# A change to a kernel

A Trainium2 kernel in raw Bass. Each change is traced through the code before it is run; then its result is given, and at the end why.

## The inputs

From the reference program:

~~~python
D_MODEL = 1024
BATCH = 1
SEQ = 256
DEPTH = 2
HEAD_DIM = 64
HEADS_A = 8
HEADS_B = 8
HEADS_C = 8
WIDTH = HEADS_A * HEAD_DIM
N_BRANCH = 3
ROPE_DIM = HEAD_DIM // 4
ROPE_THETA = 500000.0
MOBA_BLOCK = 256
MOBA_TOPK = 3
MOBA_Q_CHUNK = 32
IDX_HEADS = 8
IDX_DIM = 64
DSA_TOPK_MAX = 256
Q_BLOCK = 128
RMS_EPS = 1e-6
SECTION_SIZES = (
    WIDTH, WIDTH, WIDTH, WIDTH,
    WIDTH, WIDTH, WIDTH, WIDTH,
    WIDTH, WIDTH, WIDTH, WIDTH,
    IDX_HEADS * IDX_DIM, IDX_DIM, IDX_HEADS,
    HEADS_C,
    N_BRANCH * D_MODEL,
)
D_IN = sum(SECTION_SIZES)
SPLIT_POINTS = tuple(int(v) for v in np.cumsum(SECTION_SIZES)[:-1])
CTX_LEN = 256
GRID_W = 64
D_FF = 2816
N_MOD = 9
EPS = 1e-6
ROPE_BASE = 10000.0
MLA_HEADS = 8
MLA_NOPE = 64
MLA_ROPE = 32
MLA_V = 64
MLA_Q_LORA = 384
MLA_KV_LORA = 256
CONV_CH = 512
CONV_WIDTH = 31
GQA_HEADS = 8
GQA_KV_HEADS = 2
NA_HEADS = 8
WIN_H = 8
WIN_W = 16
EVEN_KV_COLS = MLA_KV_LORA + MLA_ROPE
EVEN_CONV_OFF = EVEN_KV_COLS + MLA_Q_LORA
def setup_inputs(seed=0):
    out = dict(first_inputs(seed))
    for name, value in second_inputs(seed + 1).items():
        if name != "x":
            out[name + "_2"] = value
    return out
def setup_inputs(seed=0):
    import zlib
    import numpy as np
    out = dict(_drawn_inputs(seed))
    spreads = {}
    factors = {'norm_gain': 3.953,
     'l0_mod_b_2': 3.499,
     'l0_ffn1_norm_2': 8.0,
     'l0_mix_norm_2': 8.0,
     'l0_mla_q_norm_2': 8.0,
     'l0_mla_w_uq_2': 3.094,
     'l0_mla_kv_norm_2': 8.0,
     'l0_mla_q_gain_2': 8.0,
     'l0_mla_k_gain_2': 8.0,
     'l0_conv_glu_b_2': 28.393,
     'l0_conv_dw_b_2': 27.893,
     'l0_conv_ln_g_2': 36.499,
     'l0_conv_ln_b_2': 41.616,
     'l0_ffn2_norm_2': 8.0,
     'l1_mod_b_2': 4.111,
     'l1_ffn1_norm_2': 8.0,
     'l1_mix_norm_2': 8.0,
     'l1_gqa_q_gain_2': 8.0,
     'l1_gqa_k_gain_2': 21.458,
     'l1_na_q_gain_2': 8.0,
     'l1_na_k_gain_2': 23.554,
     'l1_na_rpb_2': 64.0,
     'l1_ffn2_norm_2': 32.73}
    for name, (base, spread) in spreads.items():
        noise = np.random.default_rng([zlib.crc32(name.encode()), seed]).standard_normal(out[name].shape)
        drawn = base * np.exp(spread * noise) if base else spread * noise
        out[name] = __import__('jax').numpy.asarray(drawn.astype(out[name].dtype))
    for name, factor in factors.items():
        out[name] = (out[name] * factor).astype(out[name].dtype)
    return out
~~~

## The kernel

This version passes the check below. Parts that the changes do not touch are left out, as marked.

~~~python
from contextlib import ExitStack, contextmanager
import numpy as np
import concourse.bass as bass
from concourse import mybir
from concourse.alu_op_type import AluOpType as ALU
ACT = mybir.ActivationFunctionType
F32 = mybir.dt.float32
F32R = mybir.dt.float32r
BF16 = mybir.dt.bfloat16
AX_X = mybir.AxisListType.X
P = 128
D = 1024
KD = D // P
SEQ = 256
# ... lines 15 to 26 left out
MT = N_MOD * KD
# ... lines 28 to 36 left out
BANKS = 8
ROTATING = 6
BANK = 512
PARTS = 4
LAG = 3
GROUPS = 4
GW = P // GROUPS
PIECES = 2 * KH + KD
UNITS = {"b1.0.att": 12, "b1.1.att": 12, "b2.0.att": 12, "b2.1.att": 16}
CAUSAL = P + SEQ
CONV_ORDER = (3, 0, 2, 1)
PE_CONV, DVE_CONV = CONV_ORDER[0:2], CONV_ORDER[2:4]
QUADS = (TAPS + 3) // 4
REACH = SEQ + 4 * (QUADS - 1)
MOD_CHUNKS = [(l, m) for l in range(2) for m in range(MT // 2)]
# ... lines 52 to 58 stand in the diff
        return [0] * 6 + [2] * 12 + [0] * 4 + [0, 0, 4, 0, 4, 0, 4, 4] + [2] * 20 + [0, 0] + [0, 0, 4, 0, 4, 0, 4, 4]
    return [0] * 6 + [2] * 14 + [0, 0] + [0, 0, 0, 0, 4, 0, 4, 0] + [2] * 18 + [0] * 4 + [0, 0, 4, 0, 0, 4, 0, 0]
def mod_starts(nm):
    ops, out = 0, []
    for i, n in enumerate(mod_steps(nm)):
        out.append(sum((ops + a) % MOD_OPS == 0 for a in range(n)))
        ops += n
# ... lines 66 to 78 left out
def fillers(nm):
    steps = UNITS[nm] + 3
    out = [[] for _ in range(steps)]
    if nm.startswith("b1"):
        l = int(nm[3])
        for j in range(12):
            out[j + 1].append(("merge", l, j))
    elif nm == "b2.0.att":
        for at, kind in ((0, "mean"), (1, "center"), (2, "square"), (3, "var"), (4, "invert"), (5, "scale")):
            out[at].append((kind, 0, 0))
        for i, at in enumerate((6, 7, 8, 9)):
            out[at].append(("tanh", 0, i))
        for i, at in enumerate((7, 8, 9, 10)):
            out[at].append(("gate", 0, i))
        for piece, at in enumerate((5, 6, 12, 13)):
            out[at].append(("part", 0, piece))
    if nm.startswith("b1"):
        for c in range(1, 14):
            out[c].append(("split", l, c))
    if nm == "b2.1.att":
        for piece, at in enumerate((6, 7, 16, 17)):
            out[at].append(("part", 1, piece))
    return out
def weight_plan():
    plan = []
    chunks = iter(MOD_CHUNKS)
    def mods(n):
        plan.extend((f"mod{next(chunks)[0]}", 1, KD * 256) for _ in range(n))
    def fill(nm):
        for kind, l, _ in sum(fillers(nm), []):
            if kind == "merge":
                plan.append((f"b1.{l}.merge", 1, KD * 256))
    def ffn(nm):
        starts = mod_starts(nm)
        plan.extend([(f"{nm}_first", 1, KD * 256), (f"{nm}_second", 1, KD * 256)])
        mods(sum(starts[0:PARTS]))
        for half in range(2):
            at = PIECES * half
            for i in range(0 if half else PARTS, 2 * KH, 2):
                mods(starts[at + i] + starts[at + i + 1])
                plan.append((f"{nm}_in{half}", 1, KD * 256))
            for i in range(2 * KH, PIECES):
                mods(starts[at + i])
                plan.append((f"{nm}_out{half}", 1, KH * P))
    for l in range(2):
        starts = mod_starts(f"b1.{l}")
        for br in range(2):
# ... lines 126 to 133 stand in the diff
        plan += [(f"b1.{l}.branch", 6, KW * 512), (f"b1.{l}.out", 4, KD * 256)]
    for l in range(2):
        ffn(f"b2.{l}.ffn1")
        if l == 0:
            plan += [("b2.0.in", 5, KD * 256), ("b2.0.taps", 1, len(PE_CONV) * QUADS * P), ("b2.0.in", 2, KD * 256),
                     ("b2.0.uq", 2, 3 * 384), ("b2.0.ukv", 1, 2 * 1024)]
        else:
            plan += [("b2.1.in", 9, KD * 256)]
        fill(f"b2.{l}.att")
        plan += [(f"b2.{l}.out", 4, KD * 256)]
        ffn(f"b2.{l}.ffn2")
    assert next(chunks, None) is None
    return plan
# ... lines 147 to 150 left out
    at, out = 0, {}
# ... lines 152 to 155 left out
CONST, N_CONST = columns([
    ("ident", P), ("ones", GW), ("eps", 1), ("eps2", 1), ("one", 1), ("pick1", 2 * GW - 1), ("pick2", 2 * GW - 2), ("pick4", 2 * GW - 4),
    ("lora_scale", 1), ("heads_scale", 1), ("causal", CAUSAL),
    ("rot_half", P), ("cos_part", 512), ("sin_part", 512), ("upto", 512)])
LATE, _ = columns([("rot_pair", P), ("cos64", 256), ("sin64", 256), ("cos32", 256), ("sin32", 256), ("window", 512)])
# ... lines 161 to 170 left out
SEMAPHORES = (
# ... lines 172 to 174 left out
    "shifted", "squared", "summed", "tap_added", "tap_multiplied", "cleared", "normalised")
class Book:
    def __init__(self, before=None):
        self.before = before
        self.labels, self.strides, self.turns, self.banks = {}, {}, {}, {}
class Engine:
    def __init__(self, book, sems):
        self.book, self.sems = book, sems
# ... lines 183 to 185 left out
    def step(self, sem, label=None):
        n = self.count[sem.name] = self.count.get(sem.name, 0) + 1
        self.last = (sem.name, n, self.loop_name)
        for name in (label, self.next_label):
            if name is not None:
                assert name not in self.book.labels, name
                self.book.labels[name] = self.last
        self.next_label = None
        if self.loop_name is None:
            return n
        return self.turn * self.stride(self.loop_name, sem.name) + n
    def name_last(self, label):
        self.book.labels[label] = self.last
    def name_next(self, label):
        self.next_label = label
    def stride(self, loop, sem):
        return self.book.before.strides[loop, sem] if self.book.before else 1
    def at(self, label, shift=0, it=None):
        sem, n, loop = self.book.before.labels[label]
        if loop is None:
            return self.sems[sem], n
        stride = self.stride(loop, sem)
        if it is None and loop == self.loop_name:
            return self.sems[sem], self.turn * stride + (n + shift * stride)
        return self.sems[sem], n + (self.book.before.turns[loop] - 1 if it is None else it) * stride
    def new(self, label, shift=0, it=None):
        if self.book.before is None:
            return False
        sem, n, loop = self.book.before.labels[label]
        if self.loop_name is not None:
            return loop == self.loop_name or self.seen.get(sem, 0) < n
        value = self.at(label, shift, it)[1]
        if self.seen.get(sem, 0) >= value:
            return False
        self.seen[sem] = value
        return True
    @contextmanager
    def loop(self, engine, name, turns, first=0):
        before = dict(self.count)
# ... lines 225 to 228 left out
        self.book.turns[name] = turns
        for sem, n in self.count.items():
            stride = n - before.get(sem, 0)
            self.book.strides[name, sem] = stride
# ... lines 233 to 235 left out
def program(nc, book, weights, d_const, d_late, d_param, d_cond, d_x, d_ctx, d_bias, d_out):
    plan = weight_plan()
# ... lines 238 to 248 left out
    with ExitStack() as ctx:
        def sb(name, shape):
            return ctx.enter_context(nc.sbuf_tensor(name, shape, F32))
# ... lines 252 to 273 left out
        rs = sb("rs", [P, BANK])
        stat = sb("stat", [P, 4, 12])
        cond = sb("cond", [P, 2, D])
        products = ctx.enter_context(nc.sbuf_tensor("products", [P, D], BF16))
        mods = sb("mods", [P, 2, MT, 2])
# ... lines 279 to 281 left out
        psum = ctx.enter_context(nc.psum_tensor("psum", [P, BANKS, BANK], F32))
        sems = {n: ctx.enter_context(nc.semaphore(n)) for n in SEMAPHORES}
        (attended, combined, copied, exponentiated, piece_multiplied, gated,
         hidden_written, weights_rounded, weights_split, ffn_added, mixer_added, modulated, multiplied, normed,
         partnered, probs_ready, projected, rooted, roped, scales_prepared,
         shifted, squared, summed, tap_added, tap_multiplied, cleared, normalised) = sems.values()
# ... lines 288 to 298 left out
        def C(name):
            at, n = CONST[name] if name in CONST else (SHARED + LATE[name][0], LATE[name][1])
            return cst[:, at:at + n]
# ... lines 302 to 307 left out
            def take(self, *shape, area=0):
                n = int(np.prod(shape))
                v = slab[:, self.at[area]:self.at[area] + n]
                self.at[area] += n
                assert self.at[area] <= AREAS[area][1], (area, self.at)
                if len(shape) == 2:
                    v = v.rearrange("p (a b) -> p a b", a=shape[0])
                if len(shape) == 3:
                    v = v.rearrange("p (a b c) -> p a b c", a=shape[0], b=shape[1])
                return v
# ... lines 318 to 366 left out
        s2.at[0] = y_at
# ... lines 368 to 471 left out
        NORM_N = {nm: SEQ if nm in ("b1.0", "b1.1", "b2.1.n2") else TOK for nm in BEFORE}
# ... lines 473 to 515 left out
        def piece_number(nm, half, i=0):
            return piece_of[start[f"{nm}_first"][0]] + half * PIECES + i
        def tile_number(nm, half, t=0):
# ... lines 519 to 556 left out
        def _(sp):
            E = Engine(book, sems)
# ... lines 559 to 562 left out
            for c, s in enumerate(stage_of):
# ... lines 564 to 571 left out
                if c in ROTARY_AT:
                    l, m = ROTARY_AT[c]
                    copied_label, _, view = rotary_tile(l, m)
# ... lines 575 to 580 left out
                    if E.new(before if before == "partners.zero" else before + "'"):
                        sp.wait_ge(*E.at(before if before == "partners.zero" else before + "'"))
# ... lines 583 to 620 left out
        def _(pe):
            E = Engine(book, sems)
            state = dict(c=0, bank=0, o=0, rotating=BANKS)
            occupant = {}
            def take(label, rotating=None, fixed=None):
                rotating = rotating or state["rotating"]
                b = state["bank"] % rotating if fixed is None else fixed
                if fixed is None:
                    state["bank"] = (b + 1) % rotating
                if b in occupant:
                    if E.new(occupant[b] + "'"):
                        pe.wait_ge(*E.at(occupant[b] + "'"))
                occupant[b] = label
                book.banks[label] = b
                return psum[:, b, :]
# ... lines 636 to 642 left out
            def product(out, lhsT, rhs, k, n):
                return nc.tensor.matmul(out, lhsT, rhs, start=(k == 0), stop=(k == n - 1))
# ... lines 645 to 728 left out
            def tokens3(nm, c, lhs, halves, toks, first=0, close=True):
# ... lines 730 to 733 left out
                pe.wait_ge(weights_split, piece_of[c] + halves[-1] + 1)
# ... lines 735 to 780 left out
            def tokens(nm, c, w, cols, a, b, lhs, ntok, first=0, close=True):
                n = b - a
                per = BANK // n
                wv = w[:, 0:len(lhs) * cols].rearrange("p (k n) -> p k n", n=cols)
                for t in range(ntok):
# ... lines 786 to 788 left out
                    for k, (r, lab) in enumerate(lhs):
# ... lines 790 to 792 left out
                        mm = product(acc[:, n * (t % per):n * (t % per) + n], r[:, P * t:P * t + P], wv[:, k, a:b], k, len(lhs))
# ... lines 794 to 800 left out
            def half_sums(acc, k, h, start=True, stop=True, at=0):
                per = SEQ // GROUPS
                for j in range(GROUPS):
                    off = SEQ * h + per * j
                    mm = nc.tensor.matmul(acc[GW * j:GW * j + GW, at:at + per], C("ones"), squares[:, k % 4, off:off + per],
                                          start=(k == 0 and start), stop=(k == KD - 1 and stop))
                return mm
            def norm_sums(nm, some):
                halves = NORM_N[nm] // SEQ
                if some[0] == 0:
                    state["sum"] = [take(f"{nm}.sum.{h}") for h in range(halves)]
                for k in some:
                    if E.new(f"{nm}.sq{k}"):
                        pe.wait_ge(*E.at(f"{nm}.sq{k}"))
                    for h in range(halves):
                        mm = half_sums(state["sum"][h], k, h)
                    mm.then_inc(summed, 1)
                    E.step(summed, f"{nm}.c{k}")
            def last_sums(nm, h):
                if E.new(f"{nm}.sq{KD - 1}.{h}"):
                    pe.wait_ge(*E.at(f"{nm}.sq{KD - 1}.{h}"))
                half_sums(state["sum"][h], KD - 1, h).then_inc(summed, 1)
                E.step(summed, f"{nm}.c{KD - 1}.{h}")
            def norm_banks(nm, sums):
                after = nm.replace(".n", ".ffn")
                if after in FFNS:
                    first = [(piece_number(after, 0) + i) % BANKS for i in (0, 1, 2, 3, 7)]
                else:
                    rotating = 7 if nm in ("b2.0.nm", "b2.1.nm") else state["rotating"]
                    first = [state["bank"] % rotating]
                    while len(first) < PARTS * NORM_N[nm] // BANK:
# ... lines 832 to 839 stand in the diff
                    mm = product(acc[:, SEQ * h + per * j:SEQ * h + per * j + per], row, rs[:, at:at + per], 0, 1)
                mm.then_inc(summed, 1)
                E.step(summed, label)
            def norm(nm, summed_before=0):
# ... lines 844 to 855 stand in the diff
                if E.new(f"context.sq{k}"):
                    pe.wait_ge(*E.at(f"context.sq{k}"))
                half_sums(state["context"], k, 0).then_inc(summed, 1)
                E.step(summed, f"context.c{k}")
                if k == KD - 1:
                    E.name_last("context.sum")
            def joint_sums(some):
                if some[0] == 0:
                    state["sum"] = take("joint.sum")
                for k in some:
                    if E.new(f"joint.sq{k}"):
                        pe.wait_ge(*E.at(f"joint.sq{k}"))
                    half_sums(state["sum"], k, 0, stop=False)
# ... lines 869 to 882 stand in the diff
            def rotate(nm, view, mat, ready, N):
                acc = take(nm)
                if E.new(ready):
                    pe.wait_ge(*E.at(ready))
                rows = view.shape[0]
                product(acc[0:rows, 0:N], C(mat)[0:rows, 0:rows], view, 0, 1).then_inc(partnered, 1)
                E.step(partnered, nm)
            def convolve(n, wv, chunk=None):
                acc = take(f"b2.0.conv.pe{n}", fixed=6).rearrange("p (a s) -> p a s", a=2)
                pe.wait_ge(s_shift[n], 16 * 4 * GROUPS)
                for k in range(QUADS):
                    for g in range(GROUPS):
                        mm = product(acc[GW * g:GW * g + GW, :, :], wv[:, n, k, GW * g:GW * g + GW], m_shifted[n][:, g, :, 4 * k:4 * k + SEQ],
# ... lines 896 to 900 left out
            def attention(nm):
# ... lines 902 to 905 left out
                for t in range(n + 3):
                    if t < n:
# ... lines 908 to 912 left out
                        if u["kind"] == "fox":
                            for a, w in u["blocks"]:
                                for acc, lane in zip(accs, u["lanes"]):
                                    rows, hh = lane["rows"], lane["head"]
                                    at = rows.start + hh
                                    head = C("ident")[rows, at:at + 1].broadcast_to([HD, P])
                                    product(acc[:, a:a + w], head, csT[rows, 0:w], 0, 2)
                                for acc, lane in zip(accs, u["lanes"]):
                                    (lh, rh), = lane["mms"][u["blocks"].index((a, w))]
                                    mm = product(acc[:, a:a + w], lh, rh, 1, 2)
                        else:
                            for g, (a, w) in enumerate(u["blocks"]):
                                terms = len(u["lanes"][0]["mms"][g])
                                for k in range(terms):
                                    for acc, lane in zip(accs, u["lanes"]):
                                        lh, rh = lane["mms"][g][k]
                                        mm = product(acc[:, a:a + w], lh, rh, k, terms)
# ... lines 930 to 994 left out
            def conv_spread(what):
# ... lines 996 to 999 left out
                spread_rows(acc, m_roots[:, 2 if what == "center" else 3, :], 0, 1, range(GROUPS)).then_inc(multiplied, 1)
                E.step(multiplied, f"b2.0.conv.{what}")
            def ffn(nm, nn, N, then=None):
# ... lines 1003 to 1043 left out
                for half in range(2):
# ... lines 1045 to 1047 left out
                    for i in range(0 if half else PARTS, 2 * KH):
                        m = tile + i // 2 - BANKS // 2
                        if i >= BANKS:
# ... lines 1051 to 1060 left out
                    for o in range(KD):
# ... lines 1062 to 1068 left out
                        if half and then and o in (5, 6):
                            if o == 5:
                                state["bank"] = piece_number(nm, 1, 2 * KH) % BANKS
                                for i in range(2):
                                    occupant[(state["bank"] + i) % BANKS] = f"{nm}_o1.{i}"
                            norm_sums(then, range(3) if o == 5 else range(3, 5))
                for o in range(2 * bool(then), KD):
                    q = piece_number(nm, 1, 2 * KH + o)
                    occupant[q % BANKS] = f"{nm}_o1.{o}"
                state["c"] = chunks_of[f"{nm}_out1"][-1] + 1
                E.count[piece_multiplied.name] = piece_number(nm, 1, PIECES)
            def sum_piece(nm, p):
                pieces = head_norms(nm)[0]
                H = pieces[p]
                if p == 0:
                    state["sums"] = take(f"{nm}.sum", fixed=7)
# ... lines 1085 to 1087 left out
                for row, off in H["parts"]:
                    at = GW - H["pick"] - row
                    for j in range(H["per"] // P):
                        over = [(q, r) for q, O in enumerate(pieces) for r, _ in O["parts"] if j < O["per"] // P]
                        mm = product(acc[GW * j:GW * j + GW, 0:P], C(f"pick{H['pick']}")[:, at:at + GW],
# ... lines 1093 to 1095 left out
                if p == len(pieces) - 1:
                    E.name_last(f"{nm}.sum")
            def spread_pieces(nm, i):
                pieces, spreads, _, roots = head_norms(nm)
# ... lines 1100 to 1103 left out
                for row, off in H["parts"]:
                    mm = spread_rows(acc[:, off:off + H["per"]], roots, row, H["pick"], range(H["per"] // P))
                mm.then_inc(summed, 1)
                E.step(summed, f"{nm}.bc{i}")
            def rotate_pieces(nm):
                for H in head_norms(nm)[0]:
# ... lines 1110 to 1115 stand in the diff
                norm(nm, 4 * l)
                rhs = normed(nm, SEQ)
                plain = [(h_plain[:, k, :], f"{nm}.t{k}") for k in range(KD)]
                def branch_projections(br, parts="qkvg"):
                    for part in parts:
                        for j in range(2):
# ... lines 1122 to 1132 left out
                for j in range(2):
                    c, w = next_chunk()
                    features(f"{nm}.qi{j}", c, w, 256, plain, SEQ, 2)
# ... lines 1136 to 1144 left out
                for hh in range(HEADS):
# ... lines 1146 to 1151 left out
                    product(acc[:, 0:P], qiT[rows, hh // 2, 0:P], kiT[rows, 0:P], 0, 1)
                    mm = product(acc[:, P:CAUSAL], qiT[rows, hh // 2, P:SEQ], kiT[rows, :], 0, 1)
# ... lines 1154 to 1159 left out
                for t in range(QT):
                    product(acc[0:8, 0:SEQ], fz[:, t, 0:8], C("upto")[:, SEQ * t:SEQ * t + SEQ], t, QT)
                for t in range(QT):
                    product(acc[HD:HD + 8, 0:SEQ], fz[:, t, 0:8], C("upto")[:, SEQ * t:SEQ * t + SEQ], t, QT)
                for q in range(QT):
                    for t in range(QT):
                        mm = product(acc[:, SEQ + 8 * q:SEQ + 8 * q + 8],
                                     C("upto")[:, SEQ * t + P * q:SEQ * t + P * q + P], fz[:, t, 0:8], t, QT)
# ... lines 1168 to 1301 left out
        def _(act):
            E = Engine(book, sems)
# ... lines 1304 to 1308 left out
            def norm(nm, ahead=None):
# ... lines 1310 to 1314 left out
                else:
                    A(warm[:, :], C("eps"), ACT.Sqrt).then_inc(rooted, 1)
# ... lines 1317 to 1339 left out
                for h in range(N // SEQ):
                    if E.new(f"{nm}.c{KD - 1}.{h}"):
                        act.wait_ge(*E.at(f"{nm}.c{KD - 1}.{h}"))
                    A(rs[:, per * h:per * h + per], psum[:, E.bank(f"{nm}.sum.{h}"), 0:per], ACT.Sqrt, scale=1.0 / D,
                      bias=C("eps")).then_inc(rooted, 1)
                    act.wait_ge(rooted, E.step(rooted, f"{nm}.sum.{h}'"))
# ... lines 1346 to 1348 left out
            def context_squares(some):
# ... lines 1350 to 1352 left out
                for k in some:
                    if k >= 4:
                        if E.new(f"context.c{k - 4}"):
                            act.wait_ge(*E.at(f"context.c{k - 4}"))
                    A(squares[:, k % 4, 0:CTX], x[:, k, SEQ:TOK], ACT.Square).then_inc(rooted, 1)
                    act.wait_ge(rooted, E.step(rooted, f"context.sq{k}"))
            def context_root():
                per = SEQ // GROUPS
                A(rs[:, per:2 * per], bank("context.sum", per), ACT.Sqrt, scale=1.0 / D, bias=C("eps")).then_inc(rooted, 1)
                act.wait_ge(rooted, E.step(rooted, "context.sum'"))
            def joint_norm(ahead):
                for k in range(KD):
# ... lines 1365 to 1369 left out
                    if k >= 4:
                        if E.new(f"joint.c{k - 4}"):
                            act.wait_ge(*E.at(f"joint.c{k - 4}"))
# ... lines 1373 to 1375 left out
                    act.wait_ge(rooted, E.step(rooted, f"joint.sq{k}"))
                if E.new("joint.both"):
                    act.wait_ge(*E.at("joint.both"))
                per = SEQ // GROUPS
                A(rs[:, 0:per], rs[:, 0:per], ACT.Sqrt, scale=1.0 / D, bias=C("eps2")).then_inc(rooted, 1)
                act.wait_ge(rooted, E.step(rooted, "joint.deviation"))
                A(rs[:, 2 * per:3 * per], psum[:, E.bank("joint.sum"), 0:per], ACT.Sqrt, scale=1.0 / D,
                  bias=C("eps")).then_inc(rooted, 1)
                act.wait_ge(rooted, E.step(rooted, "joint.sum'"))
# ... lines 1385 to 1400 left out
            def modulate(nm, l, which, N, ahead):
                if E.new(f"{nm}.mscale"):
                    act.wait_ge(*E.at(f"{nm}.mscale"))
                for k in range(KD):
                    for g in range(N // SEQ):
# ... lines 1406 to 1408 left out
                        A(h_hi[:, k, half_of(g)], squares[:, k % 4, half_of(g)], ACT.Identity, scale=mscale[:, k, g:g + 1],
                          bias=mods[:, l, 24 * which + k, g:g + 1]).then_inc(shifted, 1)
                        at = E.step(shifted, f"{nm}.hi{k}" if g == N // SEQ - 1 else None)
                    act.wait_ge(shifted, at)
                    for g in range(N // SEQ if k else 0):
                        v = squares[:, k % 4, half_of(g)]
                        A(v, v, ACT.Identity, scale=mscale[:, k, g:g + 1],
                          bias=mods[:, l, 24 * which + k, g:g + 1]).then_inc(shifted, 1)
# ... lines 1417 to 1428 left out
            def attention(nm):
# ... lines 1430 to 1432 left out
                for t in range(n + 3):
# ... lines 1434 to 1463 left out
                    if 2 <= t < n + 2:
                        v = t - 2
                        w = units[v]["width"]
                        for i in range(2):
                            A(probsT[:, v % 2, BANK * i:BANK * i + w], bank(f"{nm}.T{v}.{i}", w), ACT.Copy).then_inc(exponentiated, 1)
# ... lines 1469 to 1476 left out
            def ffn(nm, N):
                def gate(half, i):
# ... lines 1479 to 1484 left out
                    A(squares[:, m % 4, 0:N], psum[:, q % BANKS, 0:N], ACT.Silu).then_inc(gated, 1)
# ... lines 1486 to 1499 left out
            def root(nm):
                _, _, scale, roots = head_norms(nm)
                A(roots, bank(f"{nm}.sum", P), ACT.Sqrt, scale=scale, bias=C("eps")).then_inc(rooted, 1)
                act.wait_ge(rooted, E.step(rooted, f"{nm}.sum'"))
            def conv_norm(what):
# ... lines 1505 to 1513 left out
                if what == "var":
                    A(m_roots[:, 3, :], bank("b2.0.conv.var", P), ACT.Sqrt, scale=1.0 / 512, bias=C("eps")).then_inc(copied, 1)
                    act.wait_ge(copied, E.step(copied, "b2.0.conv.var'"))
            def early_exponential():
                A(warm[:, :], C("eps"), ACT.Exp).then_inc(copied, 1)
                act.wait_ge(copied, E.step(copied))
            if E.new("warm.zero"):
                act.wait_ge(*E.at("warm.zero"))
# ... lines 1522 to 1526 left out
            for l in range(2):
# ... lines 1528 to 1568 left out
                A(fz[:, 3, :], fz[:, 2, :], ACT.Ln, bias=C("one")).then_inc(copied, 1)
# ... lines 1570 to 1700 left out
                round_chunk(c)
            norm("b2.1.n2", ffn_ahead("b2.1.ffn2"))
            modulate("b2.1.n2", 1, 2, SEQ, ffn_ahead("b2.1.ffn2"))
            ffn("b2.1.ffn2", SEQ)
        @block.gpsimd
        def _(pool):
# ... lines 1707 to 1712 stand in the diff
            if E.new("b2.0.ffn1_out.x7"):
                pool.wait_ge(*E.at("b2.0.ffn1_out.x7"))
            for n in range(len(PE_CONV)):
                nc.gpsimd.memset(m_shifted[n][3 * GW:P, :, :, REACH - 1:REACH], 0.0).then_inc(cleared, 1)
                E.step(cleared, "b2.0.conv.margin" if n else None)
            def normalise(nm):
                probs = PROBS[nm][0]
                for v, u in enumerate(ATT[nm]):
# ... lines 1721 to 1723 left out
                    for i in range(2):
                        for g, (a, w) in enumerate(u["blocks"]):
                            pv, at = probs[:, v % 3, BANK * i + a:BANK * i + a + w], 8 + G * i + g
# ... lines 1727 to 1731 left out
        def _(dve):
            E = Engine(book, sems)
            V = nc.vector
            def bank(label, N=BANK):
                if E.new(label):
                    dve.wait_ge(*E.at(label))
                return psum[:, E.bank(label), 0:N]
            def norm(nm, gain=None, ahead=None, l=None, which=None):
# ... lines 1740 to 1743 left out
                per = SEQ // GROUPS
                for h in range(N // SEQ):
                    if E.new(f"{nm}.sum.{h}'"):
                        dve.wait_ge(*E.at(f"{nm}.sum.{h}'"))
                    V.reciprocal(rs[:, per * h:per * h + per], rs[:, per * h:per * h + per]).then_inc(normed, 1)
# ... lines 1749 to 1756 left out
            def joint_norm(nm, ahead):
                for i in range(2):
                    ahead(i)
                per = SEQ // GROUPS
                if E.new("context.sum'"):
                    dve.wait_ge(*E.at("context.sum'"))
                V.reciprocal(rs[:, per:2 * per], rs[:, per:2 * per]).then_inc(normed, 1)
                E.step(normed, "context.root")
                if E.new("joint.c7"):
                    dve.wait_ge(*E.at("joint.c7"))
                acc = psum[:, E.bank("joint.sum"), :]
                V.tensor_copy(rs[:, 0:per], acc[:, per:2 * per]).then_inc(normed, 1)
                dve.wait_ge(normed, E.step(normed))
                V.scalar_tensor_tensor(out=rs[:, 0:per], in0=acc[:, 0:per], scalar=EPS, in1=rs[:, 0:per],
                                       op0=ALU.mult, op1=ALU.add).then_inc(normed, 1)
                dve.wait_ge(normed, E.step(normed, "joint.both"))
                if E.new("joint.deviation"):
                    dve.wait_ge(*E.at("joint.deviation"))
                V.reciprocal(rs[:, 0:per], rs[:, 0:per]).then_inc(normed, 1)
                E.step(normed, "joint.root")
                if E.new("joint.sum'"):
                    dve.wait_ge(*E.at("joint.sum'"))
                V.reciprocal(rs[:, 2 * per:3 * per], rs[:, 2 * per:3 * per]).then_inc(normed, 1)
                E.step(normed, "final.root")
                scaled(nm, ahead, 0, 0, R("final"))
                if E.new("final.rs"):
                    dve.wait_ge(*E.at("final.rs"))
                scale = psum[:, E.bank("final.rs"), 0:SEQ]
                for k in range(KD):
                    V.scalar_tensor_tensor(out=x[:, k, 0:SEQ], in0=x[:, k, 0:SEQ], scalar=R("final", k, 1), in1=scale,
                                           op0=ALU.mult, op1=ALU.mult).then_inc(normed, 1)
                    dve.wait_ge(normed, E.step(normed, "final.rs'" if k == KD - 1 else None))
            def scaled_plain(nm, gain, ahead):
                if E.new(f"{nm}.rs.0"):
                    dve.wait_ge(*E.at(f"{nm}.rs.0"))
# ... lines 1792 to 1805 left out
            def scaled(nm, ahead, l, which, final=None):
                N = NORM_N[nm]
                def times_root(k, h):
                    if E.new(f"{nm}.rs.{h}"):
                        dve.wait_ge(*E.at(f"{nm}.rs.{h}"))
# ... lines 1811 to 1822 left out
                def plain_first():
                    for g in range(N // SEQ):
                        if E.new(f"{nm}.t0.{g}"):
                            dve.wait_ge(*E.at(f"{nm}.t0.{g}"))
                        V.tensor_scalar(h_lo_plain[:, half_of(g)], squares[:, 0, half_of(g)], mscale[:, 0, g:g + 1],
                                        mods[:, l, 24 * which, g:g + 1], ALU.mult, ALU.add).then_inc(normed, 1)
# ... lines 1829 to 1874 left out
            def modulations(n):
                for i in range(state["mod"], state["mod"] + n):
                    (l, m), c = MOD_CHUNKS[i // MOD_OPS], mod_chunks[i // MOD_OPS]
                    t, g = divmod(i % MOD_OPS, 2)
                    k = 2 * m + t
                    if i == 0 and E.new("cond"):
                        dve.wait_ge(*E.at("cond"))
                    if i % MOD_OPS == 0:
                        dve.wait_ge(landed[c % SLOTS], 16 * (c // SLOTS + 1))
                    if i:
                        dve.wait_ge(modulated, i)
                    V.tensor_tensor_reduce(out=products[:, :], in0=slot_of(c)[:, D * t:D * t + D], in1=cond[:, g, :], scale=1.0,
                                           scalar=R(f"b2.{l}.mod_b", 2 * k + g, 1), op0=ALU.mult, op1=ALU.add,
                                           accum_out=mods[:, l, k, g:g + 1]).then_inc(modulated, 1)
                    E.step(modulated, f"w{c}" if i % MOD_OPS == MOD_OPS - 1 else None)
                    if i % MOD_OPS == MOD_OPS - 1:
                        E.name_last(f"mod{l}.{k}")
                state["mod"] += n
# ... lines 1893 to 1911 left out
            def attention(nm):
# ... lines 1913 to 1915 left out
                for t in range(n + 3):
                    if t < n:
# ... lines 1918 to 1922 left out
                        for i, lane in enumerate(u["lanes"]):
# ... lines 1924 to 1932 left out
                            if u["kind"] == "fox":
                                for g, (a, w) in enumerate(u["blocks"]):
                                    V.scalar_tensor_tensor(out=S[:, a:a + w], in0=S[:, a:a + w],
                                                           scalar=cq[:, g, lane["head"]:lane["head"] + 1],
                                                           in1=C("causal")[:, a:a + w], op0=ALU.add, op1=ALU.add).then_inc(probs_ready, 1)
# ... lines 1938 to 2010 left out
            def ffn(nm, l, N, which, ahead=None):
                def hidden(half, i):
# ... lines 2013 to 2019 left out
                    V.tensor_tensor(s_m, s_m, psum[:, q % BANKS, 0:N], ALU.mult).then_inc(hidden_written, 1)
# ... lines 2021 to 2035 left out
                steps = mod_steps(nm)
                for half in range(2):
# ... lines 2038 to 2044 left out
                    if half == 0:
# ... lines 2046 to 2048 left out
                        V.tensor_scalar(mscale[:, :, :].rearrange("p a b -> p (a b)"),
                                        mods[:, l, a:a + 8, :].rearrange("p a b -> p (a b)"), 0.5, None, ALU.mult).then_inc(scales_prepared, 1)
# ... lines 2051 to 2061 left out
            def invert(nm):
                roots = head_norms(nm)[3]
                if E.new(f"{nm}.sum'"):
                    dve.wait_ge(*E.at(f"{nm}.sum'"))
                V.reciprocal(roots, roots).then_inc(normed, 1)
# ... lines 2067 to 2075 left out
            def rope_pieces(nm):
                for H in head_norms(nm)[0]:
                    if H["rope"]:
                        cos, sin, N = H["rope"]
                        rope(nm, H["view"][:, 0:N], C(cos), C(sin), f"{H['name']}.r", N)
# ... lines 2081 to 2107 left out
            for l in range(2):
# ... lines 2109 to 2111 left out
                def rope_tile(m):
                    _, lab, view = rotary_tile(l, m)
                    dve.wait_ge(s_partner[m % 2], 64 * (4 * l + m // 2 + 1))
                    V.tensor_tensor(partner[:, m % 2, :], partner[:, m % 2, :], C("sin_part"), ALU.mult).then_inc(roped, 1)
                    dve.wait_ge(roped, E.step(roped))
                    V.tensor_tensor(view, view, C("cos_part"), ALU.mult).then_inc(roped, 1)
                    dve.wait_ge(roped, E.step(roped))
                    V.tensor_tensor(view, view, partner[:, m % 2, :], ALU.add).then_inc(roped, 1)
                    dve.wait_ge(roped, E.step(roped, lab + "'"))
                steps = mod_steps(nm)
                for n in range(16):
                    if n < 14:
                        split_chunk(flow[n + 2])
                    if l == 0 and n == 2:
# ... lines 2126 to 2132 stand in the diff
                split_chunk(flow[16])
                split_chunk(flow[17])
                if E.new(f"{nm}.wl.0'"):
                    dve.wait_ge(*E.at(f"{nm}.wl.0'"))
                zz = fz[:, 0, :].rearrange("p (a b) -> p a b", a=2)
                aa = fz[:, 1, :].rearrange("p (a b) -> p a b", a=2)
# ... lines 2139 to 2147 left out
                rope(nm, kiT, C("cos_part")[:, 0:SEQ], C("sin_part")[:, 0:SEQ], f"{nm}.rki", SEQ)
                if E.new(f"{nm}.ln"):
                    dve.wait_ge(*E.at(f"{nm}.ln"))
                V.tensor_scalar(fz[:, 2, :], fz[:, 0, :], 0.0, None, ALU.min).then_inc(combined, 1)
                dve.wait_ge(combined, E.step(combined))
                V.tensor_tensor(fz[:, 3, :], fz[:, 2, :], fz[:, 3, :], ALU.subtract).then_inc(combined, 1)
# ... lines 2154 to 2160 stand in the diff
                        split_chunk(flow[19])
                    if E.new(f"{nm}.ix{hh}'"):
                        dve.wait_ge(*E.at(f"{nm}.ix{hh}'"))
                    for q in range(QT):
                        a, b = ((0, P), (P, CAUSAL))[q]
                        rl = work[:, hh % 2, a:b]
# ... lines 2167 to 2175 left out
                V.tensor_tensor(isc, isc, C("causal"), ALU.add).then_inc(combined, 1)
# ... lines 2177 to 2188 left out
                V.scalar_tensor_tensor(out=dsa_mask, in0=dsa_mask, scalar=BLOCKED, in1=C("causal"),
# ... lines 2190 to 2320 left out
            for i in range(2 * HEADS):
                q = i % 2
                V.tensor_tensor(g_bias[:, i, :], g_bias[:, i, :], C("window")[:, SEQ * q:SEQ * q + SEQ], ALU.add).then_inc(combined, 1)
# ... lines 2324 to 2453 left out
    for n, (_, w_) in PARAM.items():
# ... lines 2455 to 2467 left out
def kernel(**inputs):
# ... lines 2469 to 2473 left out
    book = None
    for _ in range(2):
        nc = bacc.Bacc("TRN2", target_bir_lowering=False, num_devices=1)
        book = Book(book)
# ... lines 2478 to 2481 left out
~~~

## The check

Each version is built for the chip and then run in the instruction-level simulator with its race detector on. The run must end, and the outputs must be finite and agree with the reference within bounds. A version can fail by a data race, a semaphore race, a deadlock, NaN or inf, wrong values, a read of memory that it has not written, or a refusal by the build. The simulator fills memory that was never written with NaN and refuses most reads of bytes that still belong to an earlier tile.

## Change 1, to the kernel above

~~~diff
--- before.py
+++ after.py
@@ -52,7 +52,7 @@
 MOD_OPS = 4
 def mod_steps(nm):
     if nm.startswith("b1"):
-        return [12, 4]
+        return [8, 4, 4]
     if nm == "b2.1.ffn2":
         return [0] * (2 * PIECES)
     if nm == "b2.0.ffn1":
@@ -126,8 +126,10 @@
             for part in "qkvg":
                 plan.append((f"b1.{l}.{part}{br}", 2, KD * 256))
         mods(starts[0])
-        plan += [(f"b1.{l}.qi", 2, KD * 256), (f"b1.{l}.misc", 1, KD * 144), (f"b1.{l}.q2", 2, KD * 256)]
+        plan.append((f"b1.{l}.qi", 2, KD * 256))
         mods(starts[1])
+        plan += [(f"b1.{l}.misc", 1, KD * 144), (f"b1.{l}.q2", 2, KD * 256)]
+        mods(starts[2])
         for part in "kvg":
             plan.append((f"b1.{l}.{part}2", 2, KD * 256))
         fill(f"b1.{l}.att")
@@ -832,8 +834,11 @@
                         first.append((first[-1] + 1) % rotating)
                 free = [b for b in range(BANKS) if b not in first and b not in sums] + [b for b in sums if b not in first]
                 return free[0:2]
-            def spread_half(label, bank, roots, h, at):
-                acc = take(label, fixed=bank)
+            def repeat(n, bank, at=SEQ):
+                for _ in range(n):
+                    product(psum[:, bank, at:at + P], C("ident"), C("ident"), 0, 1)
+            def spread_half(label, bank, roots, h, at, taken=False):
+                acc = psum[:, bank, :] if taken else take(label, fixed=bank)
                 per = SEQ // GROUPS
                 for j in range(GROUPS):
                     row = C("ident")[:, GW * j:GW * j + 1].broadcast_to([P, P])
@@ -844,12 +849,16 @@
                 halves = NORM_N[nm] // SEQ
                 norm_sums(nm, range(summed_before, KD - 1))
                 banks = norm_banks(nm, [book.banks[f"{nm}.sum.{h}"] for h in range(halves)])
+                take(f"{nm}.rs.0", fixed=banks[0])
+                repeat(4, banks[0])
                 for h in range(halves):
                     last_sums(nm, h)
+                repeat(4 if halves == 2 else 9, banks[0])
                 for h in range(halves):
                     if E.new(f"{nm}.root.{h}"):
                         pe.wait_ge(*E.at(f"{nm}.root.{h}"))
-                    spread_half(f"{nm}.rs.{h}", banks[h], rs, h, SEQ // GROUPS * h)
+                    spread_half(f"{nm}.rs.{h}", banks[h], rs, h, SEQ // GROUPS * h, taken=h == 0)
+                repeat(6, book.banks[f"{nm}.sum.0"], 0)
             def context_sums(k):
                 if k == 0:
                     state["context"] = take("context.sum")
@@ -869,14 +878,19 @@
                     half_sums(state["sum"], k, 1, start=False, at=SEQ // GROUPS).then_inc(summed, 1)
                     E.step(summed, f"joint.c{k}")
             def joint_norm(nm):
-                joint_sums(range(4, KD))
+                joint_sums(range(4, KD - 1))
                 banks = norm_banks(nm, [book.banks["joint.sum"]])
                 if E.new("context.root"):
                     pe.wait_ge(*E.at("context.root"))
                 spread_half(f"{nm}.rs.1", banks[1], rs, 1, SEQ // GROUPS)
+                take(f"{nm}.rs.0", fixed=banks[0])
+                repeat(3, banks[0])
+                joint_sums(range(KD - 1, KD))
+                repeat(6, banks[0])
                 if E.new("joint.root"):
                     pe.wait_ge(*E.at("joint.root"))
-                spread_half(f"{nm}.rs.0", banks[0], rs, 0, 0)
+                spread_half(f"{nm}.rs.0", banks[0], rs, 0, 0, taken=True)
+                repeat(4, book.banks["context.sum"], 0)
                 if E.new("final.root"):
                     pe.wait_ge(*E.at("final.root"))
                 spread_half("final.rs", (piece_number("b2.0.ffn1", 0) + 7) % BANKS, rs, 0, 2 * SEQ // GROUPS)
@@ -1110,6 +1124,10 @@
                     if H["rope"]:
                         N = H["rope"][2]
                         rotate(f"{H['name']}.r", H["view"][:, 0:N], "rot_pair", f"{H['name']}.n", N)
+            if E.new("products.zero"):
+                pe.wait_ge(*E.at("products.zero"))
+            for _ in range(14):
+                product(psum[:, BANKS - 1, :], products[:, 0:P], products[:, 0:BANK], 0, 1)
             pe.wait_ge(s_first, 32)
             for l in range(2):
                 nm = f"b1.{l}"
@@ -1707,6 +1725,8 @@
             E = Engine(book, sems)
             nc.gpsimd.memset(warm[:, :], 0.0).then_inc(cleared, 1)
             E.step(cleared, "warm.zero")
+            nc.gpsimd.memset(products[:, 0:BANK], 0.0).then_inc(cleared, 1)
+            E.step(cleared, "products.zero")
             nc.gpsimd.memset(flat(partner), 0.0).then_inc(cleared, 1)
             E.step(cleared, "partners.zero")
             pool.wait_ge(s_first, 32)
@@ -2126,7 +2146,7 @@
                         dve.wait_ge(s_const, 16)
                     if 2 <= n % 8 < 6:
                         rope_tile(4 * (n // 8) + n % 8 - 2)
-                modulations(steps[0])
+                modulations(steps[0] + steps[1])
                 def rope_index(j):
                     rope(nm, flat(qiT[:, 2 * j:2 * j + 2, :]), C("cos_part"), C("sin_part"), f"{nm}.rqi{j}", 512)
                 rope_index(0)
@@ -2154,7 +2174,7 @@
                 dve.wait_ge(combined, E.step(combined))
                 V.tensor_copy(fz[:, 0:2, 0:8], fz[:, 3, :].rearrange("p (a b) -> p a b", a=2)).then_inc(combined, 1)
                 dve.wait_ge(combined, E.step(combined, f"{nm}.logf"))
-                modulations(steps[1])
+                modulations(steps[2])
                 split_chunk(flow[18])
                 for hh in range(HEADS):
                     if hh == 4:
~~~

### Trace

1. The hunks in order.
- `mod_steps`: the b1 list `[12, 4]` becomes `[8, 4, 4]`.
- `weight_plan`: mod chunks are placed before `qi`, after `qi` and after `q2`; this touches chunk numbers, slots and `landed`.
- New `repeat`: matmuls of `ident` by `ident` into `psum[:, bank, at:at + P]`, with no increment. `spread_half` gains `taken`.
- PE `norm`: an early `take` of `banks[0]`, repeats into it at columns 256:384, and six repeats into the `sum.0` bank at columns 0:128.
- PE `joint_norm`: the last sum is split off; repeats go into `banks[0]` and the `context.sum` bank.
- PE start: a wait on `products.zero`, then 14 matmuls reading `products` into bank 7.
- Pool: a memset of `products[:, 0:512]` on `cleared`.
- DVE: `modulations(steps[0] + steps[1])` and `modulations(steps[2])`.

2. Counts. `mod_starts` with `MOD_OPS = 4` gives [2, 1, 1] for `[8, 4, 4]`: ops 0 and 4, then 8, then 12. The old list gave [3, 1]. Both total four chunks, so `assert next(chunks, None) is None` holds. DVE runs 12 ops and then 4, as before. Per layer the stream was 16 projections, M M M, qi qi, misc, q2 q2, M; it is now M M, qi qi, M, misc, q2 q2, M.

3. Can the moved chunk close a cycle? In layer 0, chunks 16 and 17 are mods, 18 and 19 are `qi`, and 20 is the third mod. DVE waits at `dve.wait_ge(landed[c % SLOTS], 16 * (c // SLOTS + 1))` for chunk 20 before it runs `rope_index(0)` and `split_chunk(flow[16])`. Chunk 20 needs the slot of chunk 20 − SLOTS. The `qi` products read `plain` and have no printed wait on `weights_split`. `SLOTS`, `flow` and the SP waits are left out, so no cycle can be shown from the printed lines.

4. Operands. `repeat` uses a 128×128 fp32 `ident` on both sides and writes 128 fp32 columns inside one bank. The warm-up uses bf16 `products[:, 0:128]` and `products[:, 0:512]`, and its output is 512 columns, exactly one 2 KiB bank. The memset is GpSimd on SBUF, where it has access. No new SBUF is allocated.

5. First read of `products`. Pool writes columns 0:512 with `.then_inc(cleared, 1)`, value 2, and PE waits through `E.at("products.zero")`. PE reads only 0:512, so nothing unwritten is read. The later labels on `cleared` are recounted by `E.step`, so `partners.zero` moves to 3 for its waiters too.

6. Later writers of `products` and bank 7. DVE's `tensor_tensor_reduce(out=products[:, :])` first runs after the n-loop, behind `rope_tile`, which waits on `s_partner`. SP issues that copy from the projected view under a `copied_label`, so it follows real matmuls, although the wait itself is left out. The Trainium skill, "PSUM — Partial Sum Buffer", states that matmuls start and complete in program order, so any later matmul's increment also covers the 14 warm-up matmuls. Bank 7 has no earlier user, and its next writer is PE in order.

7. Early `take` in `norm`. `take(f"{nm}.rs.0", fixed=banks[0])` waits on the occupant's primed label before the first repeat. `banks` comes from `free`, which lists banks outside `first` and `sums` ahead of the sum banks. For an FFN norm `first` has 5 banks. With one sum bank, at least 2 banks are free; with two sum banks, at least 1 is free. So `banks[0]` is not an open sum bank there. In the other branch `first` holds 4·256/512 = 2 or 4·512/512 = 4 banks, leaving at least 2 free. The repeats' `start=True` therefore clears no open accumulation. The releasing labels belong to earlier work, and what produces them is left out.

8. Repeats into `banks[0]`. They write columns 256:384, while `spread_half` with h = 0 writes 0:256 in four pieces of 64, each with `start`. The reader of `rs.0` waits on the spread's increment on `summed`, which completes after the earlier repeats. Results are untouched and the order is complete.

9. Trailing `repeat(6, sum.0 bank, 0)`. Is ACT's read of that bank finished? ACT reads `psum[:, E.bank(f"{nm}.sum.{h}"), 0:per]` and steps `sum.h'`; DVE waits on it before the reciprocal, and PE waits on `root.h`, whose label line is left out. The read precedes the repeat. With one half, `banks[0]` differs from the sum bank by step 7.

10. The same repeat with two halves. For `b2.0.n2`, N = TOK, the halves number 2 and `after` is `b2.0.ffn2`. The end of `ffn` sets `state["bank"] = piece_number(nm, 1, 2 * KH) % BANKS` for a `then` norm. Write q for the next FFN's first piece. Where the next FFN follows directly, the output pieces of half 1 are the last 8 before q, so their first piece is q − 8, the same bank as q. The sums then take banks q and q+1, both inside `first` = {q, q+1, q+2, q+3, q+7}. `free` starts with q+4, q+5, q+6, so neither spread lands in a sum bank. This fits norms that follow an FFN, which are the mixer norms.

11. Step 10's placement is for norms after an FFN, so it does not cover `b2.0.n2`, which follows a mixer. There the sum banks come from `state["bank"]` with the rotation left out. If both sums lie outside `first`, then `free` = [one free bank, sum.0, sum.1] and `banks[1]` is the `sum.0` bank. `spread_half` for h = 1 then writes columns 256:512, and the repeat writes 0:128 of the same bank with no wait, while DVE's `times_root` reads `rs.1` after `dve.wait_ge(*E.at(f"{nm}.rs.{h}"))`. The Trainium skill, "PSUM — Partial Sum Buffer", says a PE write and a DVE read in one bank and quadrant collide even at disjoint columns. Whether this placement occurs depends on lines left out. `b2.1.n1` follows `b2.0.ffn2` directly, so step 10 covers it: its sums lie in `first`. For `nm` norms, at least 2 banks are free.

12. `joint_norm`. The one sum bank leaves at least 2 free banks, so `banks[0]` and `banks[1]` avoid `joint.sum`. `rs.1` is spread into `banks[1]`, and repeats into `banks[0]` do not meet it. `joint_sums(range(7, 8))` has `some[0] != 0` and keeps `state["sum"]`.

13. `repeat(4, book.banks["context.sum"], 0)`. ACT's read is covered through `context.sum'` and `context.root`. But `norm_banks` excludes only `joint.sum`, so the context bank can be `banks[0]` or `banks[1]`. If it is `banks[0]`, the repeat overwrites columns 0:128 of `rs.0` after the increment that releases DVE. If it is `banks[1]`, it hits the bank DVE reads for `rs.1`. It may also hold a later occupant, since the repeat bypasses `take`, and `context.sum` was taken by rotation before `joint.sum`. If the two were consecutive takes, the context bank is the neighbour of `joint.sum`. The repeat is safe only if that bank is in `first` or equals `joint.sum`'s bank after DVE and ACT finish. The second case fails: ACT's `joint.sum'` Sqrt reads the bank after `joint.deviation`, and PE waits only on `joint.root` before this repeat, with `final.root` coming afterwards. The bank numbers are left out.

14. Weighing. No build refusal, unwritten read or count mismatch appears. Steps 5 to 9 and 12 close on printed lines. No cycle is shown in step 3. Steps 11 and 13 show writes that bypass `take` and race only under a particular bank placement that the printed lines do not establish. No fault is certain. The riskiest access is the repeat into `context.sum`, whose printed cover is `pe.wait_ge(*E.at("context.root"))`; a race there is the likeliest failure. The forecast is a pass, narrowly.

Verdict before the run: it passes the check (chance of passing: 54 in 100).

### Result

The version failed with a data race.

~~~text
PsumBankConflict: PSUM bank conflict (core 0): DVE READ(psum) and the earlier PE WRITE(psum) both use PSUM bank 6, partitions 0-31, and nothing orders them: the earlier instruction is PE instruction #8032 and engine DVE is only synchronized with PE instructions through #8026.
Prior Instruction I-9965 :  PE Matmult out=[dt.float32@psum_set+3072:[[4096, 128], [1, 128]]] in=[dt.float32@cst_set:[[2398, 128], [1, 128]], dt.float32@cst_set:[[2398, 128], [1, 128]]] start_tensor_calc=True stop_tensor_calc=True tile_size=(128, 128) tile_position=(0, 0) 
Current Instruction I-23818 : DVE TensorTensor wait:S[summed]>=88 out=[dt.float32@squares_set+256:[[2048, 128], [1, 256]]] in=[dt.float32@x_set+256:[[4096, 128], [1, 256]], dt.float32@psum_set+3328:[[4096, 128], [1, 256]]] op=AluOpType.mult  update:S[normed]++1
~~~

## Trying a fix

Step 11's fault: with two free-list entries `[one free bank, sum.0, ...]`, bank 6 is both `sum.0` and `rs.1`. DVE reads its column 256, synchronized through PE #8026; #8032 is the sixth unordered trailing repeat. `sum.1` never enters `banks`: at least one outside bank precedes `sum.0`.

~~~diff
--- before.py
+++ after.py
@@ -859,5 +859,5 @@
                         pe.wait_ge(*E.at(f"{nm}.root.{h}"))
                     spread_half(f"{nm}.rs.{h}", banks[h], rs, h, SEQ // GROUPS * h, taken=h == 0)
-                repeat(6, book.banks[f"{nm}.sum.0"], 0)
+                repeat(6, book.banks[f"{nm}.sum.{halves - 1}"], 0)
             def context_sums(k):
                 if k == 0:
~~~

The six repeats now use the last sum bank. Its ACT read is finished before PE passes the last root wait, and no spread lands there. One-half norms are unchanged, and no count or space moves. The remaining risk is the repeat into `context.sum` in `joint_norm`; that norm precedes the reported one, and the run reached this read without a report there, so a pass is likely. Chance of passing: 85 in 100.

The patched version passed the check.

The run confirms that the reported conflict is gone and that no other one surfaces; the patched version was not run on a chip. The patch cures the fault and gives up none of the six repeats. It relies on ACT's read being over by the last root wait, whose label line is left out. The repeat into `context.sum` still bypasses `take`; the passing run reports no race there, but only the bank placement keeps it off the banks of `rs.0` and `rs.1`.

## Why change 1 failed

The Trainium skill, "PSUM — Partial Sum Buffer", gives the rule: two engines in one bank and quadrant collide even at disjoint columns. Reusing `sum.0` for `rs.1` was safe before the change, since no unguarded PE write followed the spread in `norm`. On a chip an overlap would give status 1004 and wrong reads (not run).

The trace in hindsight. Step 11 described this collision, then set it aside: "Whether this placement occurs depends on lines left out." Step 14 forecast a pass and ranked `context.sum` as riskier. The printed code allows it: `free[0:2]` reaches the sum banks only when fewer than two other banks are free, and 8 − 5 − 2 = 1 is that case. The old code could reuse `sum.0` safely, so its pass did not rule the placement out.

Step 10 is false in "which are the mixer norms": those build `first` by rotation, not from q, and `b2.1.n1` also follows an FFN. It also opens on `b2.0.n2` and concludes that "neither spread lands in a sum bank", which does not follow for a norm that comes after a mixer; step 11 withdrew this. Step 14 is false in "Steps 5 to 9 and 12 close on printed lines": steps 6, 7 and 9 each rest on a wait or label that they call left out.

Step 13 is false in "The repeat is safe only if that bank is in `first` or equals `joint.sum`'s bank": when `joint.sum` lies in `first`, three banks are free and `free[0:2]` takes two, so the context bank can also be the third, which holds neither spread.

Step 13's suspicion was not borne out: the patched version keeps the repeat into `context.sum` and passes with the race detector on. That speaks for the bank placement of this program, not for a wait.

To carry over. When filler matmuls are added into a PSUM bank without `take` or a wait, check every branch of the bank chooser, fallbacks included, for that bank holding a result another engine still reads; disjoint columns do not protect it.
